# A change to a kernel

A Trainium2 kernel in raw Bass. Each change is traced through the code before it is run; then its result is given, and at the end why.

## The inputs

From the reference program:

~~~python
D_MODEL = 1024
BATCH = 1
SEQ = 1024
DEPTH = 1
GRID_W = 64
CTX_LEN = 256
CHUNK = 128
GMLP_HEADS = 4
GMLP_W = D_MODEL // 2
GMLP_DH = GMLP_W // GMLP_HEADS
MLSTM_HEADS = 4
MLSTM_W = D_MODEL // 2
MLSTM_DH = MLSTM_W // MLSTM_HEADS
D_MIX = GMLP_W + MLSTM_W
CONV_W = 3
N_EXPERTS = 16
EC_FACTOR = 2
D_EXPERT = 2 * D_MODEL
EPS = 1e-6
U_COL = 0
VG_COL = GMLP_W
Q_COL = 2 * GMLP_W
O_COL = Q_COL + MLSTM_W
K_COL = O_COL + MLSTM_W
PROJ_W = K_COL + 2 * MLSTM_W + 4 * MLSTM_HEADS
kernel_name = 'hybrid_gmlp_mlstm_expert_choice_dit_block'
_drawn_inputs = setup_inputs
def setup_inputs(seed: int = 0) -> dict:
    key = jax.random.key(seed)
    ks = jax.random.split(key, 22)
    nrm = lambda k, shape, s: jax.random.normal(k, shape, jnp.float32) * s
    f_bias = jnp.linspace(3.0, 6.0, MLSTM_HEADS, dtype=jnp.float32)
    return {
        'x': nrm(ks[0], (BATCH, SEQ, D_MODEL), 1.0),
        'c': nrm(ks[1], (BATCH, D_MODEL), 1.0),
        'ctx': nrm(ks[2], (BATCH, CTX_LEN, D_MODEL), 1.0),
        'c_ctx': nrm(ks[3], (D_MODEL,), 1.0),
        'w_mod': nrm(ks[4], (DEPTH, D_MODEL, 6 * D_MODEL), 0.5 * D_MODEL ** -0.5),
        'b_mod': nrm(ks[5], (DEPTH, 6 * D_MODEL), 0.02),
        'norm_mix_g': 1.0 + nrm(ks[6], (DEPTH, D_MODEL), 0.02),
        'w_in': nrm(ks[7], (DEPTH, D_MODEL, PROJ_W), D_MODEL ** -0.5),
        'conv_q': nrm(ks[8], (DEPTH, CONV_W, MLSTM_W), CONV_W ** -0.5),
        'conv_k': nrm(ks[9], (DEPTH, CONV_W, MLSTM_W), CONV_W ** -0.5),
        'b_igate': nrm(ks[10], (DEPTH, 2, MLSTM_HEADS), 0.1),
        'b_fgate': f_bias + nrm(ks[11], (DEPTH, 2, MLSTM_HEADS), 0.1),
        'gmlp_ws': nrm(ks[12], (DEPTH, GMLP_HEADS, CHUNK, CHUNK), CHUNK ** -0.5),
        'gmlp_bs': 1.0 + nrm(ks[13], (DEPTH, GMLP_HEADS, CHUNK), 0.02),
        'mlstm_norm_g': 1.0 + nrm(ks[14], (DEPTH, MLSTM_W), 0.02),
        'w_out': nrm(ks[15], (DEPTH, D_MIX, D_MODEL), D_MIX ** -0.5),
        'norm_ffn_g': 1.0 + nrm(ks[16], (DEPTH, D_MODEL), 0.02),
        'w_router': nrm(ks[17], (DEPTH, D_MODEL, N_EXPERTS), D_MODEL ** -0.5),
        'w_gate_e': nrm(ks[18], (DEPTH, N_EXPERTS, D_MODEL, D_EXPERT), D_MODEL ** -0.5),
        'w_up_e': nrm(ks[19], (DEPTH, N_EXPERTS, D_MODEL, D_EXPERT), D_MODEL ** -0.5),
        'w_down_e': nrm(ks[20], (DEPTH, N_EXPERTS, D_EXPERT, D_MODEL), D_EXPERT ** -0.5),
        'final_g': 1.0 + nrm(ks[21], (D_MODEL,), 0.02),
    }
def setup_inputs(seed=0):
    import zlib
    import numpy as np
    out = dict(_drawn_inputs(seed))
    spreads = {}
    factors = {'ctx': 16.374,
     'norm_mix_g': 7.75,
     'b_igate': 64.0,
     'gmlp_bs': 8.0,
     'mlstm_norm_g': 8.0,
     'norm_ffn_g': 8.0,
     'final_g': 7.372}
    for name, (base, spread) in spreads.items():
        noise = np.random.default_rng([zlib.crc32(name.encode()), seed]).standard_normal(out[name].shape)
        drawn = base * np.exp(spread * noise) if base else spread * noise
        out[name] = jnp.asarray(drawn.astype(out[name].dtype))
    for name, factor in factors.items():
        out[name] = (out[name] * factor).astype(out[name].dtype)
    return out
~~~

## The kernel

This version passes the check below. Parts that the changes do not touch are left out, as marked.

~~~python
import math
import concourse.bass as bass
from contextlib import ExitStack
from concourse import mybir
ALU = mybir.AluOpType
ACT = mybir.ActivationFunctionType
AX = mybir.AxisListType
F32 = mybir.dt.float32
F32R = mybir.dt.float32r
BF16 = mybir.dt.bfloat16
U32 = mybir.dt.uint32
P = 128
# ... lines 13 to 15 left out
def hybrid_block(nc, x, c, ctx, c_ctx, w_mod, b_mod, norm_mix_g, w_in, conv_q, conv_k, b_igate, b_fgate,
                 gmlp_ws, gmlp_bs, mlstm_norm_g, w_out, norm_ffn_g, w_router, w_gate_e, w_up_e,
                 w_down_e, final_g, out, ffn_in, stream, modrows):
    D = x.shape[2]
    T = x.shape[1]
    TC = ctx.shape[1]
    KT = D // P
    NT = T // P
    NTC = TC // P
    NE = w_router.shape[2]
    CAP = 2 * T // NE
    H = gmlp_ws.shape[1]
    W = H * P
    DE = w_gate_e.shape[3]
    ROWS = 32 + H
    TA = TC + T
    V1 = P + 1
    R64 = 2 * H * NT
    LOG_INV_SCALE = 0.5 * math.log(P)
    assert CAP == P and W == 512 and D == 1024 and H == 4 and R64 == 64 and NTC == 2
    xf = x[0]
    cf = ctx[0]
    win = w_in[0].rearrange("(k p) n -> p k n", p=P)
    wmod = w_mod[0].rearrange("(k p) n -> p k n", p=P)
    wout = w_out[0].rearrange("(k p) n -> p k n", p=P)
    Q0, O0, K0 = 2 * W, 3 * W, 4 * W
    V0, G0 = K0 + W, K0 + 2 * W
    MOD_A = 2 * D // W
    MOD_B = 6 * D // W - MOD_A
    MOD_ORDER = [0, 2, 1, 3]
    MBQ = KT // 2
    HW = W // 2
    HP = [K0, K0 + HW, V0, V0 + HW, W, W + HW, 0, HW, Q0, Q0 + HW, O0, O0 + HW]
    HALF = 512
    NH2 = T // HALF
    GROUPS = [("g", h, 0, 0) for h in range(NH2)] + [("k", ct, h, 0) for ct in range(2) for h in range(NH2)]
    WAVE = len(GROUPS)
    GROUPS += [("gc", 0, 0, 0)] + [("kc", ct, 0, 0) for ct in range(2)]
    GROUPS += [("k", ct, h, 1) for ct in (2, 3) for h in range(NH2)] + [("kc", ct, 0, 1) for ct in (2, 3)]
    for hf in range(2):
        GROUPS += [("vc", n, hf, 2 + hf) for n in range(NTC)] + [("v", n, hf, 2 + hf) for n in range(NT)]
    for hf in range(2):
        GROUPS += [("vg", n, hf, 4 + hf) for n in range(NT)]
    for kind, first in (("u", 6), ("q", 8), ("o", 10)):
        GROUPS += [(kind, ct, h, first + ct // 2) for ct in range(H) for h in range(NH2)]
    GAT = {g[0:3]: n for n, g in enumerate(GROUPS)}
    HP_FIRST = [min(n for n, g in enumerate(GROUPS) if g[3] == i) for i in range(len(HP))]
    HP_LAST = [max(n for n, g in enumerate(GROUPS) if g[3] == i) for i in range(len(HP))]
    def pbank(g):
        return g if g < WAVE else (g - WAVE) % 4
    XS = 8
    XR = 4
    MSLOT = 2
    ESLOT = 4
    GUC = DE // W
# ... lines 71 to 77 stand in the diff
        BASE = 16512
        KB = 1024
        SMALL, G2R, RA, HT, YG, KTR, VTR, QVR, YMR, TAIL, TOP = (
            0, 2816, 6912, 39680, 105216, 121600, 137984, 158624, 175008, 191392, 212856)
        HS, SR, KN, WK = HT, HT + 16 * KB, HT + 32 * KB, HT + 48 * KB
        def at(off, name, shape, dt=F32):
            return nc.alloc_sbuf_tensor_at(name, shape, dt, offset=BASE + off)
        def region(a, b):
            top = [a]
            def take(name, shape, dt=F32):
                off = top[0]
                size = math.prod(shape[1:]) * (2 if dt == BF16 else 4)
                top[0] = off + (size + 31) // 32 * 32
                assert top[0] <= b, (name, top[0], b)
                return at(off, name, shape, dt)
            return take
        def sem(name):
            return es.enter_context(nc.semaphore(name))
        sm = region(SMALL, G2R)
        ident = sm("ident", [P, P])
        ones = sm("ones", [P, P])
        vcol = sm("vcol", [P, P])
        scol = sm("scol", [P, KT, 2])
        mod = sm("mod", [P, 2 * KT, 2])
        amix = sm("amix", [P, KT, 2])
        stat = sm("stat", [P, 4, 16])
        idx_f = sm("idx_f", [P, NE])
        idx_u = sm("idx_u", [P, NE], U32)
        gatec = sm("gatec", [P, NE])
        epsc = sm("epsc", [P, 1])
        floorc = sm("floorc", [P, 1])
        identb = sm("identb", [P, P], BF16)
        gbias = sm("gbias", [P, 1])
        g2row = at(G2R, "g2row", [P, D])
        vecs = at(G2R, "vecs", [P, P])
        wsraw = at(G2R + 512, "wsraw", [P, H, P])
        wsT = at(G2R, "wsT", [P, H, P])
        bsb = at(G2R + 2 * KB, "bsb", [P, H, P])
        bdm = at(G2R, "bdm", [P, H, P], F32R)
        bdf = at(G2R + 2 * KB, "bdf", [P, H, P], F32R)
        hpr = [at(RA + i * 16 * KB, f"hpr{i}", [P, KT, HW]) for i in range(2)]
        hpl = [at(RA + i * 16 * KB, f"hpl{i}", [P, KT, HW], F32R) for i in range(2)]
        hph = [at(RA + i * 16 * KB + 8 * KB, f"hph{i}", [P, KT, HW], F32R) for i in range(2)]
        ring = at(RA, "ring", [P, MSLOT, KT, W])
        hTr = at(HT, "hTr", [P, KT, T])
        hTl = at(HT, "hTl", [P, KT, T], F32R)
        hTh = at(HT + 32 * KB, "hTh", [P, KT, T], F32R)
        hcr = at(YG, "hcr", [P, KT, TC])
        hcl = at(YG, "hcl", [P, KT, TC], F32R)
        hch = at(YG + 8 * KB, "hch", [P, KT, TC], F32R)
        moda = [at(o, f"moda{n}", [P, KT, W]) for n, o in enumerate((HT + 32 * KB, HT + 48 * KB, KTR, QVR))]
        wgr = at(VTR, "wgr", [P, KT, P])
        wgl = at(VTR, "wgl", [P, KT, P], F32R)
        wgh = at(VTR + 4 * KB, "wgh", [P, KT, P], F32R)
        mrow = at(VTR + 8 * KB, "mrow", [2, MOD_A, W])
        xs = [at(o + i % 4 * 4 * KB, f"xs{i}", [P, D]) for i, o in enumerate([YMR] * 4 + [RA + 16 * KB] * 4)]
# ... lines 134 to 140 left out
        ygTh = at(RA + 16 * KB, "ygTh", [P, H, T], F32R)
        ymTl = at(YMR, "ymTl", [P, H, T], F32R)
        ymTh = [at(VTR + ((NTC + n) * H * V1 * 4 + 31) // 32 * 32, f"ymTh{n}", [P, H, P], F32R) for n in range(NT)]
        wor = [at(o, f"wor{n}", [P, KT, W]) for n, o in enumerate((RA, KTR))]
        wol = [at(o, f"wol{n}", [P, KT, W], F32R) for n, o in enumerate((RA, KTR))]
        woh = [at(o, f"woh{n}", [P, KT, W], F32R) for n, o in enumerate((KN, SR))]
        mbw = at(YMR, "mbw", [P, 3, 2, W])
        macc = at(YMR + 12 * KB, "macc", [P, 2, W])
# ... lines 149 to 163 left out
        tl = region(TAIL, TOP)
# ... lines 165 to 167 left out
        knc = at(TAIL, "knc", [P, NTC, H, P])
        vwc = at(TAIL + 4 * KB, "vwc", [P, NTC, H, V1])
        sel = at(TAIL, "sel", [P, 2 * NT, P], F32R)
# ... lines 171 to 204 left out
        x2 = [at(o, f"x2_{i}", [P, D]) for i, o in enumerate((QVR + 12 * KB, VTR))]
        h2 = at(WK, "h2", [P, 2, D])
        h2T = at(WK + 8 * KB, "h2T", [P, 2, KT, P])
        oq = region(QVR, YMR)
        grow = oq("grow", [P, D])
        a2row = oq("a2row", [P, D])
        b2row = oq("b2row", [P, D])
        ffng = at(WK + 12 * KB, "ffng", [P, D])
        ot = region(TAIL, TOP)
        wr = ot("wr", [P, KT, NE])
        aff = ot("aff", [P, NT // 2, 2, 32])
        eaff = ot("eaff", [P, NT, NE])
        lgT = ot("lgT", [NE, NT, P])
# ... lines 218 to 223 left out
        topm = ot("topm", [P, NE])
        xe = at(HS, "xe", [P, D])
        xeh = at(HS + 4 * KB, "xeh", [P, KT, P], F32R)
        xel = at(HS + 8 * KB, "xel", [P, KT, P], F32R)
        yw = at(HS + 12 * KB, "yw", [P, D])
        wh = at(YG, "wh", [P, 4, KT * W // 2], F32R)
        wlv = [at(o, f"wl{i}", [P, KT * W // 2], F32R)[:] for i, o in enumerate((VTR, VTR + 8 * KB, YMR, YMR + 8 * KB))]
        hidh = at(WK, "hidh", [P, DE // P, P], F32R)
        hidl = at(WK + 8 * KB, "hidl", [P, DE // P, P], F32R)
        ring2 = at(SR, "ring2", [P, ESLOT - MSLOT, KT, W])
# ... lines 234 to 236 left out
        fgrow = eq("fgrow", [P, D])
        tok = eq("tok", [P, D])
        ev = region(VTR + 16 * KB, QVR)
# ... lines 240 to 266 left out
        gains_in = sem("gains_in")
# ... lines 268 to 334 left out
        x2_out = [sem(f"x2_out{i}") for i in range(2)]
        h2_out = [sem(f"h2_out{i}") for i in range(2)]
        h2_t = sem("h2_t")
        h2_c = sem("h2_c")
        rt_done = sem("rt_done")
        lg_c = sem("lg_c")
        lg_t = sem("lg_t")
        ex_arg = sem("ex_arg")
        ex_done = sem("ex_done")
        aff_ready = sem("aff_ready")
        aff_t = sem("aff_t")
        top_ready = sem("top_ready")
        top_t = sem("top_t")
        idx_ready = sem("idx_ready")
        e_in = [sem(f"e_in{i}") for i in range(ESLOT)]
        hi_done = sem("hi_done")
        lo_done = sem("lo_done")
        mm_done = sem("mm_done")
        idxg_ready = sem("idxg_ready")
        xe_in = sem("xe_in")
        xe_t = sem("xe_t")
        xeh_done = sem("xeh_done")
        xel_done = sem("xel_done")
        sil_done = sem("sil_done")
        hid_done = sem("hid_done")
        hid_t = sem("hid_t")
        hidh_done = sem("hidh_done")
        hidl_done = sem("hidl_done")
        yw_done = sem("yw_done")
        added = sem("added")
        gate_ready = sem("gate_ready")
        fin_in = [sem(f"fin_in{i}") for i in range(NT)]
        froot_ready = sem("froot_ready")
        fin_ready = sem("fin_ready")
        out_in = sem("out_in")
        tok_sum = sem("tok_sum")
        tok_sq = sem("tok_sq")
        tok_root = sem("tok_root")
        tok_ready = sem("tok_ready")
        tok_out = sem("tok_out")
        def chain(eng, s):
            n = [0]
            def link(ins):
                n[0] += 1
                ins.then_inc(s, 1)
                eng.wait_ge(s, n[0])
            return link
# ... lines 382 to 388 stand in the diff
            n = KT * W // 2
            return v[:, m % 2 * n:(m % 2 + 1) * n]
        VROW = {}
        row = 0
        for name, n in (("b_mod", 6 * KT), ("c", KT), ("c_ctx", KT), ("mix_g", KT),
                        ("conv_q", 3 * H), ("conv_k", 3 * H), ("mlstm_g", H)):
            VROW[name] = row
            row += n
        NVEC = row
        HEAD_PE = "r0 t0 t1 t2 t3 t4 c0 r1 t5 t6 c1 t7 t8 t9 r2".split()
        HEAD_ACT = "t0 t1 t2 t3 e0 e1 t4 e2 t5 e3 e4 t6 t7 g t8 t9 e5 e6 e7 e8 e9 w".split()
        HEAD_DVE = "t0 t1 t2 t3 r0 e0 e1 t4 e2 e3 c0 t5 e4 t6 t7 g t8 t9 r1 e5 e6 c1 e7 e8 e9".split()
        STEPS = [(j, d) for j in range(NT) for d in range(2)]
        NS = len(STEPS)
        NSU = NS - 2
        def chunk(s):
            j, d = STEPS[s]
            return j if d == 0 else NT - 1 - j
        ORDER = [chunk(s) for s in range(NT, NS)]
        WO_TURN = [(0, 0), (0, 2), (1, 0), (1, 2), (0, 4), (0, 6), (1, 4), (1, 6)]
        ROOTS = [[slice(2, 6)], [slice(0, 2), slice(6, 8)]]
        assert sorted(ORDER[0:4]) == [2, 3, 4, 5]
        def obank(t):
            return 6 if t == 0 else 2 * (t % 2)
        def hbank(n):
            return 4 + n % 2 if n < 4 else 6
        def col(kind, d, c0):
            a = "UWE".index(kind) * R64 + 32 * d + c0
            return cols[:, a:a + 8 * (H - 1) + 1:8]
        def ctx_col(d, n):
            a = 3 * R64 + n * ROWS + 32 * d
            return cols[:, a:a + H]
        def num_view(b):
            return ps[:, 4 + b, 0:2 * V1].rearrange("p (a v) -> p a v", v=V1)
        XS_TURNS = [len(range(i, NTC + NT, XS)) for i in range(XS)]
        def tbank(t):
            return 2 * (t % 3)
        block = es.enter_context(nc.Block())
        @block.gpsimd
        def _(pool):
            link = chain(pool, pool_step)
            def head_consts():
                link(pool.memset(ident[:], 0.0))
                link(pool.affine_select(out=ident[:], in_=ident[:], compare_op=ALU.not_equal, fill=1.0, base=0,
                                        pattern=[[-1, P]], channel_multiplier=1))
                pool.memset(ones[:], 1.0)
                pool.memset(epsc[:], EPS)
# ... lines 436 to 463 left out
                                          base=0, pattern=[[0, H], [sign, P]], channel_multiplier=-sign)
            link(last)
            pool.sem_inc(consts_in, 1)
            pool.wait_ge(xt_ready, NTC + NT)
            pool.wait_ge(mod_in[MOD_A - 1], 16)
            def mod_load(q):
                i, k = q // MBQ, 2 * (q % MBQ)
                if q >= 3:
                    pool.wait_ge(mb_done, q - 2)
                pool.dma_start(mbw[:, q % 3], wmod[:, k:k + 2, (MOD_A + i) * W:(MOD_A + i + 1) * W])\
                    .then_inc(x_in[q % 3], 16)
            for q in range(3):
                mod_load(q)
            pool.wait_ge(ws_t, 1)
            pool.dma_start(bsb[:], gmlp_bs[0].partition_broadcast(P)).then_inc(bs_in, 16)
            pool.wait_ge(pj_done, GAT["gc", 0, 0] + 1)
            pool.memset(vt[:, :, :, P:V1], 1.0).then_inc(consts_in, 1)
            for q in range(3, MOD_B * MBQ):
                mod_load(q)
            pool.wait_ge(modb_done, MOD_B - 1)
            pool.dma_start(macc[0:MOD_B, 0, :], b_mod[0, MOD_A * W:(MOD_A + MOD_B) * W].rearrange("(i n) -> i n", n=W))\
                .then_inc(bs_in, 16)
            pool.wait_ge(modb_ready, 1)
            pool.dma_start(modrows.rearrange("a (i n) -> (a i) n", n=W), macc[0:MOD_B, 0, :]).then_inc(modrows_out, 16)
            pool.wait_ge(cols_ready, 1)
            pool.wait_ge(pj_free, GAT["v", NT - 1, 1] + 1)
            for s in range(NSU):
                d, c0 = STEPS[s][1], chunk(s)
                if s >= 2:
                    pool.wait_ge(su_done, s - 1)
                else:
                    pool.wait_ge(pj_done, len(GROUPS))
                w = col("W", d, c0).unsqueeze(2).to_broadcast([P, H, V1])
                pool.tensor_tensor(vw[:, s % 2], vt[:, NTC + c0], w, ALU.mult).then_inc(vw_done, 1)
            pool.wait_ge(su_done, NSU)
            pool.wait_ge(f_done, NS)
            pool.wait_ge(qs_done, NS)
            pool.dma_start(wr[:], w_router[0].rearrange("(k p) n -> p k n", p=P)).then_inc(op_in, 16)
            for dst, src, s in ((grow, modrows[:, 0:D], op_in), (b2row, modrows[:, D:2 * D], op_in),
                                (a2row, modrows[:, 2 * D:3 * D], op_in), (ffng, norm_ffn_g, op_in),
                                (g2row, modrows[:, 3 * D:4 * D], gains_in)):
                pool.dma_start(dst[:], src[0].partition_broadcast(P)).then_inc(s, 16)
            for t in range(NT):
                if t >= 2:
                    pool.wait_ge(x2_out[t % 2], 16 * (t // 2))
                    pool.wait_ge(h2_ready, t - 1)
# ... lines 510 to 516 stand in the diff
            def gather(e):
                pool.sem_inc(pool_turn, 1)
                pool.indirect_dma_start(
                    out=xe[:, :], out_offset=None, in_=ffn_in,
                    in_offset=bass.IndirectOffsetOnAxis(ap=idx_e[:, 0:1], axis=0)).then_inc(xe_in, 16)
            def scatter(e):
                pool.wait_ge(yw_done, e + 1)
                pool.sem_inc(pool_turn, 1)
                pool.indirect_dma_start(
                    out=stream, out_offset=bass.IndirectOffsetOnAxis(ap=idx_e[:, 1:2], axis=0),
# ... lines 527 to 532 stand in the diff
            with pool.Fori(1, NE - 1) as e:
                scatter(e - 1)
                pool.wait_ge(idxg_ready, e + 2)
                pool.wait_ge(xe_t, 2 * e + 2)
                gather(e + 1)
                pool.wait_ge(added, 16 * e)
            scatter(NE - 2)
            pool.wait_ge(added, 16 * (NE - 1))
            pool.indirect_dma_start(
                out=tok[:, :], out_offset=None, in_=stream,
                in_offset=bass.IndirectOffsetOnAxis(ap=idx_u[:, NE - 1:NE], axis=0)).then_inc(xe_in, 16)
            pool.wait_ge(out_in, 16 * NT)
            pool.wait_ge(tok_ready, 2)
            pool.indirect_dma_start(
                out=out[0], out_offset=bass.IndirectOffsetOnAxis(ap=idx_u[:, NE - 1:NE], axis=0),
                in_=yw[:, :], in_offset=None).then_inc(tok_out, 16)
            pool.wait_ge(tok_out, 16)
        @block.sync
        def _(sp):
            def half_piece(i):
                if i >= 2:
                    sp.wait_ge(pj_done, HP_LAST[i - 2] + 1)
                sp.dma_start(hpr[i % 2][:], win[:, :, HP[i]:HP[i] + HW]).then_inc(hp_in[i % 2], 16)
            def mod_piece(n):
                a = MOD_ORDER[n] * W
                sp.dma_start(moda[n][:], wmod[:, :, a:a + W]).then_inc(mod_in[n], 16)
            a = MOD_ORDER[0] * W
            sp.dma_start(moda[0][:, 0:KT // 2], wmod[:, 0:KT // 2, a:a + W]).then_inc(mod_in[0], 16)
            sp.wait_ge(mod_in[0], 32)
            mod_piece(1)
            half_piece(0)
            mod_piece(2)
            mod_piece(3)
            sp.wait_ge(xt_ready, XS)
            half_piece(1)
            sp.wait_ge(pj_free, NH2)
            for n, t in enumerate((gi, gf)):
                for d in range(2):
                    r = n * 2 * H + d * H
                    sp.dma_start(ffn_in[r:r + H, :], t[32 * d:32 * d + H, TC:TA]).then_inc(gst_out, 16)
            sp.wait_ge(gst_out, 64)
            for n, t in enumerate((rI, rF)):
                src = ffn_in[n * 2 * H:(n + 1) * 2 * H, :].rearrange("r (c t) -> (r c) t", t=P)
                sp.dma_start(t[:], src).then_inc(gl_in, 16)
            for i in range(2, len(HP)):
                half_piece(i)
            sp.wait_ge(pj_done, HP_LAST[len(HP) - 2] + 1)
            sp.dma_start(wor[0][:], wout[:, :, 0:W]).then_inc(hp_in[0], 16)
            sp.wait_ge(kt_t, NT)
            sp.dma_start(wor[1][:], wout[:, :, W:2 * W]).then_inc(hp_in[1], 16)
            def eslot(m):
                return ring[:, m] if m < MSLOT else ring2[:, m - MSLOT]
            def load(e, m):
                if m < 2 * GUC:
                    w, c0 = (w_gate_e, w_up_e)[m % 2], m // 2 * W
                    src = w[0][e, :, c0:c0 + W].rearrange("(k p) n -> p k n", p=P)
                    dst = eslot(m % ESLOT)
                else:
                    r0 = (m - 2 * GUC) * DK * P
                    src = w_down_e[0][e, r0:r0 + DK * P, :].rearrange("(k p) n -> p k n", p=P)
                    dst = eslot(m % ESLOT).rearrange("p k n -> p (k n)").rearrange("p (k n) -> p k n", k=DK)
                sp.dma_start(dst, src).then_inc(e_in[m % ESLOT], 16)
            for m in range(EC):
                if m < ESLOT:
                    sp.wait_ge(op_done, NT)
                else:
                    sp.wait_ge(lo_done, 2 * (m - ESLOT + 1))
                load(0, m)
            with sp.Fori(1, NE) as e:
# ... lines 602 to 614 stand in the diff
            link = chain(act, act_step)
            rows = {"b_mod": b_mod[0], "c": c[0], "c_ctx": c_ctx, "mix_g": norm_mix_g[0],
                    "conv_q": conv_q[0].rearrange("j n -> (j n)"), "conv_k": conv_k[0].rearrange("j n -> (j n)"),
                    "mlstm_g": mlstm_norm_g[0]}
            for name, v in rows.items():
                n = v.shape[0] // P
                act.dma_start(vecs[VROW[name]:VROW[name] + n, :], v.rearrange("(r p) -> r p", p=P)).then_inc(vecs_in, 16)
            a = MOD_ORDER[0] * W
            act.dma_start(moda[0][:, KT // 2:], wmod[:, KT // 2:, a:a + W]).then_inc(mod_in[0], 16)
            act.dma_start(wsraw[:], gmlp_ws[0].rearrange("h p q -> p h q")).then_inc(ws_in, 16)
            act.wait_ge(vcol_ready, 1)
            act.activation(scol[:].rearrange("p k c -> p c k"),
                           vcol[:, VROW["c"]:VROW["c"] + 2 * KT].rearrange("p (c k) -> p c k", c=2),
                           ACT.Silu).then_inc(scol_ready, 1)
            act.wait_ge(consts_in, 1)
            def token_square(t):
                act.wait_ge(x_in[t % XS], 16 * (t // XS + 1))
                if t >= 1:
                    act.wait_ge(ss_ready, t)
                link(act.activation(raw[:, 1:1 + D], xs[t % XS][:], ACT.Square, accum_out=stat[:, 0, t:t + 1]))
                act.activation(stat[:, 1, t:t + 1], stat[:, 0, t:t + 1], ACT.Sqrt, bias=epsc[:],
                               scale=1.0 / D).then_inc(ss_ready, 1)
            def norm_copy(t):
                act.wait_ge(xt_ready, t + 1)
                hk = KT // 2
                dst = hcr[:, 0:hk, t * P:(t + 1) * P] if t < NTC else hTr[:, 0:hk, (t - NTC) * P:(t - NTC + 1) * P]
                act.activation(dst, ps[:, tbank(t), :].rearrange("p (k t) -> p k t", k=hk), ACT.Copy).then_inc(xt_free_a, 1)
            def gates_high():
                act.wait_ge(gates_in, 8 * 16)
                act.activation(wgh[:], wgr[:], ACT.Copy).then_inc(hp_hi, 1)
            def piece_high(i):
                act.wait_ge(hp_in[i % 2], 16 * (i // 2 + 1))
                act.activation(hph[i % 2][:], hpr[i % 2][:], ACT.Copy).then_inc(hp_hi, 1)
            for what in HEAD_ACT:
                if what == "g":
                    gates_high()
                elif what == "w":
                    piece_high(0)
                else:
                    {"t": token_square, "e": norm_copy}[what[0]](int(what[1:]))
            for k in range(KT):
                act.wait_ge(h_mod, k + 1 if k < KT // 2 else k + 1 + KT // 2)
                act.activation(hTh[:, k], hTr[:, k], ACT.Copy).then_inc(h_hi, 1)
            act.wait_ge(h_mod, 2 * KT)
            act.activation(hch[:], hcr[:], ACT.Copy).then_inc(h_hi, 1)
            act.wait_ge(ws_t, 1)
            act.activation(wsT[:], ps[:, 6, :].rearrange("p (h q) -> p h q", h=H), ACT.Copy).then_inc(wsT_ready, 1)
# ... lines 662 to 848 left out
                act.wait_ge(h2_t, t + 1)
                if t >= 2:
                    act.wait_ge(rt_done, t - 1)
                act.activation(h2T[:, t % 2], two(4, 6).rearrange("p (k t) -> p k t", k=KT),
                               ACT.Copy).then_inc(h2_c, 1)
            def logit_copy(t):
                act.wait_ge(rt_done, t + 1)
                act.activation(lgT[:, ORDER[t], :], ps[0:NE, 7, 0:P], ACT.Copy).then_inc(lg_c, 1)
            for t in range(NT):
                act.wait_ge(x2_ready, t + 1)
                act.dma_start(stream[ORDER[t] * P:(ORDER[t] + 1) * P, :], x2[t % 2][:]).then_inc(x2_out[t % 2], 16)
                if t >= 1:
                    act.wait_ge(ss2_ready, t)
                link(act.activation(h2[:, t % 2], x2[t % 2][:], ACT.Square, accum_out=stat[:, 0, t:t + 1]))
                act.activation(stat[:, 1, t:t + 1], stat[:, 0, t:t + 1], ACT.Sqrt, bias=epsc[:],
                               scale=1.0 / D).then_inc(ss2_ready, 1)
                if t >= 1:
                    act.wait_ge(h2_ready, t)
                    act.dma_start(ffn_in[ORDER[t - 1] * P:(ORDER[t - 1] + 1) * P, :], h2[:, (t - 1) % 2, :]).then_inc(h2_out[(t - 1) % 2], 16)
                    feature_copy(t - 1)
                if t >= 2:
                    logit_copy(t - 2)
                if t + 5 < NT:
                    head_scale(t + 5)
                if t + 3 < NT:
                    gated_high(t + 3)
            act.wait_ge(h2_ready, NT)
            act.dma_start(ffn_in[ORDER[NT - 1] * P:(ORDER[NT - 1] + 1) * P, :], h2[:, (NT - 1) % 2, :]).then_inc(h2_out[(NT - 1) % 2], 16)
            logit_copy(NT - 2)
            feature_copy(NT - 1)
            logit_copy(NT - 1)
            act.wait_ge(ex_arg, 1)
            act.activation(eaff[:], eaff[:], ACT.Exp).then_inc(ex_done, 1)
            def features_high(e, r):
                act.wait_ge(xe_t, 2 * e + r + 1)
                hk = KT // 2
                act.activation(xeh[:, r * hk:(r + 1) * hk], ps[:, 7, :].rearrange("p (k t) -> p k t", k=hk),
                               ACT.Copy).then_inc(xeh_done, 1)
            def split_high(e, m, first):
                if m % 2 == 0:
                    pm = m // 2
                    act.wait_ge(e_in[pm % ESLOT], e * (16 * EC // ESLOT) + 16 * (pm // ESLOT + 1))
                if not first or m >= 4:
                    act.wait_ge(mm_done, e * (2 * EC) + m - 3)
                act.activation(whv[m % 4], eview(m), ACT.Copy).then_inc(hi_done, 1)
            def final_root(t):
# ... lines 895 to 909 stand in the diff
                        if not first or q >= 2:
                            act.wait_ge(hid_done, e * GUC + q - 1)
                        act.activation(sil[:, q % 2], ps[:, 2 * (q % 2), :], ACT.Silu).then_inc(sil_done, 1)
                    if m % 4 == 1 and 9 <= m < 4 * GUC + 6:
                        q = (m - 9) // 4
                        act.wait_ge(hid_t, e * GUC + q + 1)
                        act.activation(hidh[:, 4 * q:4 * q + 4], ps[:, 4, :].rearrange("p (k t) -> p k t", k=4),
                                       ACT.Copy).then_inc(hidh_done, 1)
                    if not last and m in (21, 23):
                        features_high(e + 1, (m - 21) // 2)
            for m in range(4):
                split_high(0, m, True)
            act.wait_ge(idx_ready, 1)
            features_high(0, 0)
            features_high(0, 1)
            expert(0, True, False)
            with act.Fori(1, NE - 1) as e:
                expert(e, False, False)
            expert(NE - 1, False, True)
            for t in range(EARLY, NT):
                final_root(t)
            for n in range(2):
                act.wait_ge(tok_sum, n + 1)
                act.activation(xe[:, n * W:(n + 1) * W], tok[:, n * W:(n + 1) * W], ACT.Square,
                               accum_out=lastst[:, 0, n:n + 1]).then_inc(tok_sq, 1)
            act.wait_ge(tok_sq, 3)
            act.activation(lastst[:, 2, 0:1], lastst[:, 1, 0:1], ACT.Sqrt, bias=epsc[:],
                           scale=1.0 / D).then_inc(tok_root, 1)
        @block.tensor
        def _(pe):
            def mm(o, l, r, start, stop):
                return pe.matmul(o, l, r, start=start, stop=stop)
            def mm3(o, lh, ll, rh, rl, start, stop):
                mm(o, ll, rh, start, False)
                mm(o, lh, rl, False, False)
                return mm(o, lh, rh, False, stop)
            pe.wait_ge(consts_in, 1)
            pe.wait_ge(vecs_in, 16 * 7)
            pe.transpose(ps[:, 4, 0:NVEC], vecs[0:NVEC, :], ident[0:NVEC, 0:NVEC]).then_inc(vec_t, 1)
            def token_tile(t):
                pe.wait_ge(xn_ready, t + 1)
                if t >= 3:
                    pe.wait_ge(xt_free_a, t - 2)
                    pe.wait_ge(xt_free_v, t - 2)
                for k in range(KT):
                    last = pe.transpose(ps[:, tbank(t) + k // 4, k % 4 * P:(k % 4 + 1) * P],
# ... lines 956 to 1175 left out
            def weights_low(n, k):
                pe.wait_ge(wo_lo, WO_TURN.index((n, k // 2 * 2)) + 1)
# ... lines 1178 to 1224 left out
            def route(t):
# ... lines 1226 to 1230 left out
                for k in range(KT):
                    last = mm(ps[0:NE, 7, 0:P], wr[:, k, :], h2T[:, t % 2, k], k == 0, k == KT - 1)
# ... lines 1233 to 1241 left out
            for n in range(NT):
                last = pe.transpose(ps[:, 6, n * NE:(n + 1) * NE], lgT[:, n, :], ident[0:NE, 0:NE])
# ... lines 1244 to 1252 left out
            def features(e, r):
# ... lines 1254 to 1259 left out
                for k in range(hk):
                    last = pe.transpose(ps[:, 7, k * P:(k + 1) * P], xe[:, (r * hk + k) * P:(r * hk + k + 1) * P],
                                        ident[:])
                last.then_inc(xe_t, 1)
            def expert(e, first, last_one):
                pe.wait_ge(xel_done, 2 * e + 2)
                for m in range(2 * EC):
                    pe.wait_ge(hi_done, e * (2 * EC) + m + 1)
                    pm, hf = m // 2, m % 2
                    if pm < 2 * GUC:
# ... lines 1270 to 1279 left out
                        pe.wait_ge(lo_done, e * (2 * EC) + m + 1)
# ... lines 1281 to 1283 left out
                    else:
# ... lines 1285 to 1289 left out
                        for kk in range(hk):
                            for n in range(2):
                                w = whv[m % 4][:, kk * D + n * W:kk * D + (n + 1) * W]
                                mm(ps[:, 5 + n, :], hidh[:, k0 + kk], w, k0 + kk == 0, False)
                                mm(ps[:, 5 + n, :], hidl[:, k0 + kk], w, False, False)
                        pe.wait_ge(lo_done, e * (2 * EC) + m + 1)
                        for kk in range(hk):
                            for n in range(2):
                                last = mm(ps[:, 5 + n, :], hidh[:, k0 + kk],
                                          wlv[m % 4][:, kk * D + n * W:kk * D + (n + 1) * W],
# ... lines 1300 to 1309 left out
                    if not last_one and m in (17, 19):
# ... lines 1311 to 1314 left out
            with pe.Fori(1, NE - 1) as e:
                expert(e, False, False)
            expert(NE - 1, False, True)
        @block.vector
        def _(dve):
# ... lines 1320 to 1322 left out
            def token_norm(t):
                dve.wait_ge(ss_ready, t + 1)
                link(dve.reciprocal(stat[:, 2, t:t + 1], stat[:, 1, t:t + 1]))
                dve.tensor_scalar(xs[t % XS][:], xs[t % XS][:], stat[:, 2, t:t + 1], None,
# ... lines 1327 to 1696 left out
            def normed(t):
                dve.wait_ge(ss2_ready, t + 1)
                link(dve.reciprocal(stat[:, 2, t:t + 1], stat[:, 1, t:t + 1]))
                link(dve.scalar_tensor_tensor(out=h2[:, t % 2], in0=x2[t % 2][:], scalar=stat[:, 2, t:t + 1],
# ... lines 1701 to 1722 left out
            lg = ps[:, 6, 0:NT * NE].rearrange("p (n e) -> p n e", n=NT)
            link(dve.memset(aff[:], 0.0))
            link(dve.tensor_reduce(srt[:, 0, :], lg, AX.X, ALU.max))
            dve.tensor_tensor(eaff[:], lg, srt[:, 0, :].unsqueeze(2).to_broadcast([P, NT, NE]),
# ... lines 1727 to 1730 left out
            for q in range(2):
                n = slice(q * NT // 2, (q + 1) * NT // 2)
                last = dve.tensor_tensor(aff[:, :, q, 0:NE], eaff[:, n],
                                         srt[:, 1, n].unsqueeze(2).to_broadcast([P, NT // 2, NE]), ALU.mult)
# ... lines 1735 to 1752 left out
            ia, ib, va, vb = (topc[:, i, q, 0:NE] for i in range(2) for q in range(2))
            dve.tensor_tensor(gatec[:], va, vb, ALU.max)
            dve.tensor_tensor(topm[:], va, vb, ALU.is_ge)
            link(dve.tensor_tensor(idx_f[:], ia, ib, ALU.subtract))
            link(dve.tensor_tensor(idx_f[:], idx_f[:], topm[:], ALU.mult))
            link(dve.tensor_tensor(idx_u[:], idx_f[:], ib, ALU.add))
            dve.nop().then_inc(idx_ready, 1)
            def gather_index(e):
                dve.tensor_copy(idx_e[:, 0:1], idx_u[:, bass.ds(e, 1)]).then_inc(idxg_ready, 1)
            def features_low(e, r):
                hk = KT // 2
                dve.wait_ge(xeh_done, 2 * e + r + 1)
                dve.tensor_tensor(xel[:, r * hk:(r + 1) * hk], ps[:, 7, :].rearrange("p (k t) -> p k t", k=hk),
                                  xeh[:, r * hk:(r + 1) * hk].bitcast(F32), ALU.subtract).then_inc(xel_done, 1)
            def weighted(e, loop):
                if loop:
                    dve.wait_ge(added, 16 * (e + 0))
                dve.tensor_copy(idx_e[:, 1:2], idx_u[:, bass.ds(e, 1)])
                link2(dve.tensor_copy(gate_e[:, 0:1], gatec[:, bass.ds(e, 1)]), e)
                dve.wait_ge(mm_done, e * (2 * EC) + 2 * EC)
                dve.scalar_tensor_tensor(out=yw[:], in0=two(5, 7), scalar=gate_e[:, 0:1], in1=g2row[:],
                                         op0=ALU.mult, op1=ALU.mult).then_inc(yw_done, 1)
            def link2(ins, e):
                ins.then_inc(gate_ready, 1)
                dve.wait_ge(gate_ready, e + 1)
            def split_low(e, m):
                dve.wait_ge(hi_done, e * (2 * EC) + m + 1)
                dve.tensor_tensor(wlv[m % 4], eview(m), whv[m % 4].bitcast(F32), ALU.subtract).then_inc(lo_done, 1)
            def expert(e, first, last_one, second=False):
                for m in range(2 * EC):
                    if not first or m >= 2:
                        split_low(e, m)
                    if m == 3 and not first:
                        weighted(e - 1, not second)
                    if m == 5 and not last_one:
                        dve.wait_ge(xe_in, e * 16 + 16)
                        gather_index(e + 1)
                    if m % 4 == 3 and 7 <= m < 4 * GUC + 4:
                        q = (m - 7) // 4
                        dve.wait_ge(sil_done, e * GUC + q + 1)
                        if not first or q >= 2:
                            dve.wait_ge(hid_t, e * GUC + q - 1)
                        dve.tensor_tensor(hid[:, q % 2], ps[:, 2 * (q % 2) + 1, :], sil[:, q % 2],
                                          ALU.mult).then_inc(hid_done, 1)
                    if m % 4 == 1 and 9 <= m < 4 * GUC + 6:
                        q = (m - 9) // 4
                        dve.wait_ge(hidh_done, e * GUC + q + 1)
                        dve.tensor_tensor(hidl[:, 4 * q:4 * q + 4], ps[:, 4, :].rearrange("p (k t) -> p k t", k=4),
# ... lines 1801 to 1814 stand in the diff
            for i in range(2):
                dve.wait_ge(x2_out[i], 16 * (NT // 2))
                dve.wait_ge(h2_out[i], 16 * (NT // 2))
            for m in range(2):
                split_low(0, m)
            features_low(0, 0)
            features_low(0, 1)
            expert(0, True, False)
            expert(1, False, False, True)
# ... lines 1824 to 1831 stand in the diff
                last = dve.scalar_tensor_tensor(out=yw[:, n * W:(n + 1) * W], in0=ps[:, 5 + n, :],
                                                scalar=gatec[:, NE - 1:NE], in1=g2row[:, n * W:(n + 1) * W],
                                                op0=ALU.mult, op1=ALU.mult)
            link(last)
            dve.wait_ge(xe_in, 16 * (NE + 1))
# ... lines 1837 to 1842 stand in the diff
            link(dve.reciprocal(lastst[:, 2, 1:2], lastst[:, 2, 0:1]))
            for n in range(2):
                dve.scalar_tensor_tensor(out=yw[:, n * W:(n + 1) * W], in0=tok[:, n * W:(n + 1) * W],
                                         scalar=lastst[:, 2, 1:2], in1=fgrow[:, n * W:(n + 1) * W],
                                         op0=ALU.mult, op1=ALU.mult).then_inc(tok_ready, 1)
_INS = ['x', 'c', 'ctx', 'c_ctx', 'w_mod', 'b_mod', 'norm_mix_g', 'w_in', 'conv_q', 'conv_k', 'b_igate', 'b_fgate',
        'gmlp_ws', 'gmlp_bs', 'mlstm_norm_g', 'w_out', 'norm_ffn_g', 'w_router', 'w_gate_e', 'w_up_e', 'w_down_e',
        'final_g']
def kernel(**inputs):
    import numpy as np
    from concourse import bacc
    from concourse.bass_utils import run_bass_kernel_spmd
    nc = bacc.Bacc("TRN2", target_bir_lowering=False, num_devices=1)
    arrays, args = {}, []
    for name in _INS:
        a = np.ascontiguousarray(inputs[name])
        arrays[f"in_{name}"] = a
        args.append(nc.dram_tensor(f"in_{name}", a.shape, mybir.dt.from_np(a.dtype), kind="ExternalInput").ap())
    shape = inputs["x"].shape
    out = nc.dram_tensor("out_0", shape, F32, kind="ExternalOutput").ap()
    ffn_in = nc.dram_tensor("ffn_in", shape[1:], F32, kind="Internal").ap()
    stream = nc.dram_tensor("stream", shape[1:], F32, kind="Internal").ap()
    modrows = nc.dram_tensor("modrows", (1, 4 * shape[2]), F32, kind="Internal").ap()
    hybrid_block(nc, *args, out, ffn_in, stream, modrows)
    r = run_bass_kernel_spmd(nc, [arrays], core_ids=[0])
    return r.results[0]["out_0"]
~~~

## The check

Each version is built for the chip and then run in the instruction-level simulator with its race detector on. The run must end, and the outputs must be finite and agree with the reference within bounds. A version can fail by a data race, a semaphore race, a deadlock, NaN or inf, wrong values, a read of memory that it has not written, or a refusal by the build. The simulator fills memory that was never written with NaN and refuses most reads of bytes that still belong to an earlier tile.

## Change 1, to the kernel above

~~~diff
--- before.py
+++ after.py
@@ -71,7 +71,9 @@
     DK = KT * W // D
     DC = DE // P // DK
     EC = 2 * GUC + DC
-    EARLY = 3
+    FT = 5
+    EARLY = 7
+    FIN_AT = [11 + 2 * t for t in range(EARLY)]
     assert EC % ESLOT == 0 and MOD_A == 4 and MOD_B == 8 and WAVE == 6
     es = ExitStack()
     with es:
@@ -382,7 +384,7 @@
         def two(a, b):
             return ps[:, a:b, :].rearrange("p b n -> p (b n)")
         whv = [wh[:, i, :] for i in range(4)]
-        finv = ring[:, :, :, :].rearrange("p s k n -> p (s k n)").rearrange("p (t d) -> p t d", t=NT)
+        fin = [at(TAIL + t * 4 * KB if t < FT else RA + (t - FT) * 4 * KB, f"fin{t}", [P, D]) for t in range(NT)]
         def eview(m):
             i = m // 2 % ESLOT
             v = (ring[:, i] if i < MSLOT else ring2[:, i - MSLOT]).rearrange("p k n -> p (k n)")
@@ -510,7 +512,6 @@
                 pool.dma_start(x2[t % 2][:], xf[ORDER[t] * P:(ORDER[t] + 1) * P, :]).then_inc(x_in[XR + t % 2], 16)
             pool.wait_ge(gains_in, 16)
             pool.wait_ge(idx_ready, 1)
-            pool.dma_start(fgrow[:], final_g.partition_broadcast(P)).then_inc(gains_in, 16)
             for i in range(2):
                 pool.wait_ge(h2_out[i], 16 * (NT // 2))
                 pool.wait_ge(x2_out[i], 16 * (NT // 2))
@@ -527,6 +528,7 @@
                     in_=yw[:, :], in_offset=None, compute_op=ALU.add).then_inc(added, 16)
             pool.wait_ge(idxg_ready, 1)
             gather(0)
+            pool.dma_start(fgrow[:], final_g.partition_broadcast(P)).then_inc(gains_in, 16)
             pool.wait_ge(idxg_ready, 2)
             pool.wait_ge(xe_t, 2)
             gather(1)
@@ -602,13 +604,14 @@
                 for m in range(EC):
                     sp.wait_ge(lo_done, e * (2 * EC) + 2 * (m - ESLOT + 1))
                     load(e, m)
-            sp.wait_ge(lo_done, 2 * EC * (NE - 1) + 2 * (EC - 2))
             sp.wait_ge(added, 16 * (NE - 1))
             for t in range(NT):
-                sp.dma_start(finv[:, t, :], stream[t * P:(t + 1) * P, :]).then_inc(fin_in[t], 16)
+                if t == FT:
+                    sp.wait_ge(lo_done, 2 * EC * (NE - 1) + 2 * (EC - MSLOT - 1))
+                sp.dma_start(fin[t][:], stream[t * P:(t + 1) * P, :]).then_inc(fin_in[t], 16)
             for t in range(NT):
                 sp.wait_ge(fin_ready, t + 1)
-                sp.dma_start(out[0][t * P:(t + 1) * P, :], finv[:, t, :]).then_inc(out_in, 16)
+                sp.dma_start(out[0][t * P:(t + 1) * P, :], fin[t][:]).then_inc(out_in, 16)
             sp.wait_ge(out_in, 16 * NT)
         @block.scalar
         def _(act):
@@ -895,15 +898,15 @@
                 act.wait_ge(fin_in[t], 16)
                 if t >= 1:
                     act.wait_ge(froot_ready, t)
-                link(act.activation(xe[:], finv[:, t, :], ACT.Square, accum_out=stat[:, 0, t:t + 1]))
+                link(act.activation(xe[:], fin[t][:], ACT.Square, accum_out=stat[:, 0, t:t + 1]))
                 act.activation(stat[:, 1, t:t + 1], stat[:, 0, t:t + 1], ACT.Sqrt, bias=epsc[:],
                                scale=1.0 / D).then_inc(froot_ready, 1)
             def expert(e, first, last):
                 for m in range(2 * EC):
                     if not first or m >= 4:
                         split_high(e, m, first)
-                    if last and m >= 2 * EC - EARLY:
-                        final_root(m - 2 * EC + EARLY)
+                    if last and m in FIN_AT:
+                        final_root(FIN_AT.index(m))
                     if m % 4 == 3 and 7 <= m < 4 * GUC + 4:
                         q = (m - 7) // 4
                         act.wait_ge(mm_done, e * (2 * EC) + 4 * q + 4)
@@ -1801,14 +1804,14 @@
                                           hidh[:, 4 * q:4 * q + 4].bitcast(F32), ALU.subtract).then_inc(hidl_done, 1)
                     if not last_one and m in (21, 23):
                         features_low(e + 1, (m - 21) // 2)
-                    if last_one and m >= 2 * EC - EARLY:
-                        final_scale(m - 2 * EC + EARLY)
+                    if last_one and m in FIN_AT:
+                        final_scale(FIN_AT.index(m))
             def final_scale(t):
                 dve.wait_ge(froot_ready, t + 1)
                 link(dve.reciprocal(stat[:, 2, t:t + 1], stat[:, 1, t:t + 1]))
                 if t == 0:
                     dve.wait_ge(gains_in, 32)
-                dve.scalar_tensor_tensor(out=finv[:, t, :], in0=finv[:, t, :], scalar=stat[:, 2, t:t + 1],
+                dve.scalar_tensor_tensor(out=fin[t][:], in0=fin[t][:], scalar=stat[:, 2, t:t + 1],
                                          in1=fgrow[:], op0=ALU.mult, op1=ALU.mult).then_inc(fin_ready, 1)
             dve.wait_ge(idx_ready, 1)
             dve.tensor_copy(idx_e[:, 0:1], idx_u[:, 0:1]).then_inc(idxg_ready, 1)
@@ -1824,8 +1827,6 @@
             with dve.Fori(2, NE - 1) as e:
                 expert(e, False, False)
             expert(NE - 1, False, True)
-            for t in range(EARLY, NT):
-                final_scale(t)
             dve.wait_ge(added, 16 * (NE - 1))
             dve.wait_ge(mm_done, 2 * EC * NE)
             for n in range(2):
@@ -1837,6 +1838,8 @@
             for n in range(2):
                 dve.tensor_tensor(tok[:, n * W:(n + 1) * W], tok[:, n * W:(n + 1) * W],
                                   yw[:, n * W:(n + 1) * W], ALU.add).then_inc(tok_sum, 1)
+            for t in range(EARLY, NT):
+                final_scale(t)
             dve.wait_ge(tok_sq, 2)
             dve.tensor_tensor(lastst[:, 1, 0:1], lastst[:, 0, 0:1], lastst[:, 0, 1:2], ALU.add).then_inc(tok_sq, 1)
             dve.wait_ge(tok_root, 1)
~~~

### Trace

**Step 1. The hunks in order.**
- Constants: `EARLY` goes from 3 to 7, `FT = 5`, and `FIN_AT = [11 + 2 * t ...]` = 11, 13, 15, 17, 19, 21, 23.
- `finv` (a view over the whole ring at RA) becomes `fin[t]`: t = 0..4 at TAIL, t = 5..7 at RA.
- Pool: the `fgrow` load (`gains_in`) moves from after `idx_ready` to after `gather(0)`.
- SP: the wait `lo_done >= 2*EC*(NE-1) + 2*(EC-2)` goes. `added` stays in front of `fin[0]`, and a smaller `lo_done` wait comes at t = 5.
- ACT: `final_root` reads `fin[t]` and is called at `m in FIN_AT` of the last expert.
- DVE: `final_scale` does the same, on `fin[t]`, `stat` and `fgrow`.
- DVE tail: `final_scale(7)` moves behind the `tok_sum` adds.

**Step 2. Constants.** KT = 8, W = 512, D = 1024, so DK = 4. DE = 2048 gives GUC = 4 and DC = 4, so EC = 12 and each expert has 24 half pieces, m = 0..23. The last expert is e = 15, with base 15 * 24 = 360 on `hi_done`, `lo_done` and `mm_done`. Expert 0 gives 24 `lo_done` (two before `expert(0,...)`, 22 inside it), so the base holds.

**Step 3. Bytes of `fin`.** TAIL = 191392. Five rows of 4096 B end at 211872, and TOP is 212856, so they fit with 984 B over. The printed tenants of TAIL (`wr`, `aff`, `eaff`, `lgT`) belong to routing, which ends before `idx_ready`; SP's wait on `added` follows pool's wait on `idx_ready`. The lines that place `eq` (234 to 236) are left out, so whether `sil`, `hid`, `fgrow` or `tok` share TAIL is not shown. `fin5..7` take RA to RA + 12 KiB, inside ring slot 0 (16 KiB).

**Step 4. Is slot 0 free at t = 5?** The new wait is 360 + 2*(12-2-1) = 378, so m = 0..17 of expert 15 are split. Slot 0 holds pieces 0, 4 and 8, and piece 8 is m = 16 and 17. DVE's `split_low` for m = 17 first waits for `hi_done` 378, so ACT's read is finished too. This overwrite is closed.

**Step 5. `fgrow`.** Its load still raises `gains_in` from 16 to 32, after pool's own wait at 16. `final_scale(0)` waits `gains_in` 32 before its read. No wait is lost for the reader.

**Step 6. Who lets `final_root(0)` run?** It waits `fin_in[0]` at 16. That comes from SP, behind `sp.wait_ge(added, 16 * (NE - 1))` = 240. The last such increment is `scatter(14)`, which needs `yw_done` 15, from DVE's `weighted(14)` at m = 3 of expert 15. ACT's split 3 comes well before its m = 11, and PE's expert 14 is finished with `mm_done` 360. The `added` leg alone makes no cycle.

**Step 7. What stands before that wait in SP's own stream?** The `added` wait comes after `with sp.Fori(1, NE) as e:`, whose last trip is e = 15. Each load there has
`sp.wait_ge(lo_done, e * (2 * EC) + 2 * (m - ESLOT + 1))`.
For e = 15:
- m = 4: 360 + 2 = 362
- m = 8: 360 + 10 = 370
- m = 9: 360 + 12 = 372
- m = 10: 360 + 14 = 374
- m = 11: 360 + 16 = 376

So SP issues no `fin` load until `lo_done` is 376, meaning DVE has finished `split_low` for m = 15 of expert 15. Does DVE get there without `fin_in[0]`?

**Step 8. ACT in expert 15.** m = 0..10 run through. At m = 11, `split_high(15, 11, False)` runs: piece 5 is loaded, since its wait was 364, and `mm_done` 368 comes from PE. `hi_done` becomes 372. Next, `if last and m in FIN_AT: final_root(FIN_AT.index(m))` calls `final_root(0)`, whose first line is `act.wait_ge(fin_in[t], 16)`. ACT stops there. Neither the SiLU of q = 1 nor `split_high` for m = 12 is reached.

**Step 9. DVE in expert 15.** `split_low(15, 11)` waits `hi_done` 372, which is met, and `lo_done` becomes 372. At the same m, 11 % 4 == 3, so q = 1 and DVE waits `sil_done` >= 15*4 + 2 = 62. ACT issues that SiLU only after `final_root(0)`, so DVE stops. Were it past that point, `final_scale(0)` would wait `froot_ready` 1, and `split_low` for m = 12 would need `hi_done` 373. All three depend on ACT leaving `final_root(0)`.

**Step 10. The cycle.** `lo_done` is held at 372. SP passes load m = 9 (372) and stands at load m = 10 (374). It never reaches `added` or `fin[0]`. ACT waits for SP's `fin_in[0]`, SP waits for DVE's `lo_done` 374, and DVE waits for ACT's `sil_done` 62. Can another stream raise one of these? `fin_in[0]` is raised only by SP's `fin` load, `lo_done` only by `split_low`, and `sil_done` only by ACT's SiLU. None is outside the cycle. PE only follows `hi_done` and `lo_done`, and pool only brings `added` to 240.

**Step 11. Cross-check with the old placement.** With `EARLY = 3` the first root stood at m = 21. ACT had by then split 0..21 and DVE could reach `lo_done` 380 at m = 19, so SP's 376 and the removed 360 + 20 = 380 were both reachable. With the new list, m = 11 and also m = 13 come before half piece 15, the last one SP needs before any `fin` load.

**Step 12. Remaining places.** `final_scale(7)` after `tok_sum` waits `froot_ready` 8, which ACT gives before its wait on `tok_sum`, so there is no cycle in the tail. The square's scratch `xe` was last read for expert 15's features, which ACT awaited through `xe_t`. The in-place `fin[t]` scaling follows `froot_ready`.

**Step 13. Weighing.** The order in SP's stream is fixed by program text and does not depend on timing, so the stop in expert 15 is certain on every schedule. The one open point, the unseen placement of `eq`, would matter only after a `fin` load, and none is ever issued. The forecast is a hang in the last expert, with SP, ACT and DVE waiting on each other.

Verdict before the run: it deadlocks (chance of passing: 3 in 100).

### Result

The version deadlocked.

~~~text
DeadlockException: Deadlock detected!
simulate(): machine quiescent with 9 timeline(s) still parked — deadlock:
  Core 0: ACT waits for SP, SP waits for DVE, DVE waits for ACT.
  The program has branches, so an instruction said to be still to come may never run.
  Core 0: ACT is stuck at I-1632 (Activation, kernel.py:901): fin_in0 (Sem238) is 0 and must be >= 16. SP I-618 (DMACopy, kernel.py:611) would add 16, but comes 7 instructions after I-7950, where SP is stuck.
  Core 0: SP is stuck at I-7950 (FusedRegOps, just before kernel.py:596): lo_done (Sem223) is 372 and must be >= 374. DVE I-7849 (TensorTensor, kernel.py:1783) would add 1, but comes 5 instructions after I-7841, where DVE is stuck; 11 more instructions would add to it.
  Core 0: DVE is stuck at I-7841 (EventSemaphore, just before kernel.py:1798): sil_done (Sem230) is 61 and must be >= 62. ACT I-1637 (Activation, kernel.py:915) would add 1, but comes 5 instructions after I-1632, where ACT is stuck; 2 more instructions would add to it.
  Core 0: PE is stuck at I-5988 (EventSemaphore, just before kernel.py:1311): hid_done (Sem231) is 61 and must be >= 62. DVE I-7842 (TensorTensor, kernel.py:1798) would add 1, but comes 1 instruction after I-7841, where DVE is stuck; 2 more instructions would add to it.
  Core 0: PL is stuck at I-463 (EventSemaphore, 
~~~

## Trying a fix

Step 10 found this cycle: ACT at `fin_in0` 0 of 16, SP at `lo_done` 372 of 374, DVE at `sil_done` 61 of 62. This repair puts the first root behind ACT's split 15, since SP needs 376 before its `fin` loads as they stand, and keeps seven roots inside the expert.

~~~diff
--- before.py
+++ after.py
@@ -74,5 +74,5 @@
     FT = 5
     EARLY = 7
-    FIN_AT = [11 + 2 * t for t in range(EARLY)]
+    FIN_AT = [15 + t for t in range(EARLY)]
     assert EC % ESLOT == 0 and MOD_A == 4 and MOD_B == 8 and WAVE == 6
     es = ExitStack()
~~~

At m = 15 ACT has already raised `hi_done` to 376, and DVE's `split_low` for 15 comes before its wait on the third SiLU, so SP passes 376. Root 5 stands at m = 20, after the splits that give its 378. The last root is at m = 21, below 24. What remains is the left-out placement of `eq`: `fin` rows are loaded now, and a tenant of TAIL would be overwritten. Its tensors likely lie elsewhere, so passing is likely. Chance of passing: 86 in 100.

The patched version passed the check.

The run confirms that the cycle is gone and that the root positions 15 to 21 build and run; the patched version was not run on a chip. The forecast guessed at the left-out placement of `eq`, and the checker found no fault there. The patch cures the fault. It gives up the starts at m = 11 and 13 and the spacing of two half pieces. Peeling SP's last trip, with the first five `fin` loads ahead of piece 10, is another place, untested.

## Why change 1 failed

The deciding rule is in the code: each engine's stream stops at its own unmet wait, so a DMA is issued only after every wait in front of it in its stream is met. In the original kernel `EARLY = 3` put the first root at m = 21, behind all the half pieces that SP's last weight loads need.

A chip would hang too; the Trainium skill's page on debugging hangs lists unsatisfiable semaphore waits as a cause.

The trace in hindsight. The forecast was right. Steps 7 to 10 decided it, and their values 372, 374 and 62 hold. Two side remarks are wrong, and neither touches the cycle. Step 10 says that PE only follows `hi_done` and `lo_done`, but the message shows PE stuck on `hid_done`, which DVE raises. Step 3's list of the printed tenants of TAIL leaves out `knc`, `vwc`, `sel` and `topm`. Step 3 left the place of `eq` open because its lines are left out. The deadlocked run does not settle that, but the patched version keeps `fin` at TAIL and the checker found no fault there. The patched version also keeps the bound 378 for the rows at RA and the moved `fgrow` load, which fits steps 4 and 5.

To carry over. When a consumer's wait is moved earlier in a software pipeline, list every wait that stands before the producing DMA in its own issuing stream, and check that each is met by work that does not itself need the consumer to get past its new position.
